# A change to a kernel

A Trainium2 kernel in raw Bass. Each change is traced through the code before it is run; then its result is given, and at the end why.

## The inputs

From the reference program:

~~~python
D_MODEL = 2048
BATCH = 1
SEQ = 256
DEPTH = 1
DEC_BATCH = 8
DEC_SEQ = 8
PAST_LEN = 2048
PAGE_SIZE = 128
A_WIDTH = D_MODEL // 4
A_GROUPS = 4
A_DIM = A_WIDTH // A_GROUPS
CHUNK = 128
B_WIDTH = D_MODEL // 2
B_HEAD_DIM = 64
B_HEADS = B_WIDTH // B_HEAD_DIM
M_WIDTH = D_MODEL // 4
M_HEADS = 4
M_HEAD_DIM = M_WIDTH // M_HEADS
N_MEM = 256
DILATIONS = ((128, 1), (512, 4), (2048, 16))
WINDOW_MAX = 2048
N_BUCKETS = 32
MAX_DISTANCE = 2048
N_GROUPS = 4
EXPERTS_PER_GROUP = 8
N_EXPERTS = N_GROUPS * EXPERTS_PER_GROUP
TOP_K = 2
EXPERT_FF = D_MODEL // 8
IN_COLS = 2 * A_WIDTH + 3 * B_WIDTH + M_WIDTH
EPS = 1e-6
kernel_name = "hybrid_gmlp_dilated_memory_hmoe_step"
_drawn_inputs = setup_inputs
def setup_inputs(seed: int = 0) -> dict:
    key = jax.random.key(seed)
    ks = jax.random.split(key, 32)
    f32 = jnp.float32
    def nrm(k, shape, scale=1.0):
        return jax.random.normal(k, shape, f32) * scale
    def gain(k, shape):
        return 1.0 + 0.01 * jax.random.normal(k, shape, f32)
    wb = min(WINDOW_MAX, PAST_LEN)
    dsc = D_MODEL ** -0.5
    return {
        "x_prompt": nrm(ks[0], (BATCH, SEQ, D_MODEL)),
        "x_sample": nrm(ks[1], (DEC_BATCH, DEC_SEQ, D_MODEL)),
        "mem_prompt": nrm(ks[2], (BATCH, N_MEM, D_MODEL)),
        "cache_win_k": nrm(ks[3], (DEPTH, DEC_BATCH, wb, B_HEADS, B_HEAD_DIM)),
        "cache_win_v": nrm(ks[4], (DEPTH, DEC_BATCH, wb, B_HEADS, B_HEAD_DIM)),
        "cache_mem_k": nrm(ks[5], (DEPTH, DEC_BATCH, N_MEM, M_HEADS, M_HEAD_DIM)),
        "cache_mem_v": nrm(ks[6], (DEPTH, DEC_BATCH, N_MEM, M_HEADS, M_HEAD_DIM)),
        "rel_bias": nrm(ks[7], (N_BUCKETS, B_HEADS), 0.2),
        "g_mix": gain(ks[8], (DEPTH, D_MODEL)),
        "w_in": nrm(ks[9], (DEPTH, D_MODEL, IN_COLS), dsc),
        "g_av": gain(ks[10], (DEPTH, A_GROUPS, A_DIM)),
        "w_s": nrm(ks[11], (DEPTH, A_GROUPS, CHUNK, CHUNK), CHUNK ** -0.5),
        "b_s": nrm(ks[12], (DEPTH, A_GROUPS, CHUNK), 0.1),
        "g_qb": gain(ks[13], (DEPTH, B_HEAD_DIM)),
        "g_kb": gain(ks[14], (DEPTH, B_HEAD_DIM)),
        "g_qm": gain(ks[15], (DEPTH, M_HEAD_DIM)),
        "g_km": gain(ks[16], (DEPTH, M_HEAD_DIM)),
        "g_mem": gain(ks[17], (DEPTH, D_MODEL)),
        "w_mem_kv": nrm(ks[18], (DEPTH, D_MODEL, 2 * M_WIDTH), dsc),
        "w_out": nrm(ks[19], (DEPTH, D_MODEL, D_MODEL), dsc),
        "g_ffn": gain(ks[20], (DEPTH, D_MODEL)),
        "w_router_group": nrm(ks[21], (DEPTH, D_MODEL, N_GROUPS), dsc),
        "w_router_expert": nrm(ks[22], (DEPTH, N_GROUPS, D_MODEL, EXPERTS_PER_GROUP), dsc),
        "w_gate": nrm(ks[23], (DEPTH, N_EXPERTS, D_MODEL, EXPERT_FF), dsc),
        "w_up": nrm(ks[24], (DEPTH, N_EXPERTS, D_MODEL, EXPERT_FF), dsc),
        "w_down": nrm(ks[25], (DEPTH, N_EXPERTS, EXPERT_FF, D_MODEL), EXPERT_FF ** -0.5),
    }
def setup_inputs(seed=0):
    import zlib
    import numpy as np
    out = dict(_drawn_inputs(seed))
    spreads = {}
    factors = {'g_mix': 3.21,
     'g_av': 4.063,
     'g_qb': 8.0,
     'g_kb': 5.852,
     'g_qm': 8.0,
     'g_km': 5.476,
     'g_mem': 5.628}
    for name, (base, spread) in spreads.items():
        noise = np.random.default_rng([zlib.crc32(name.encode()), seed]).standard_normal(out[name].shape)
        drawn = base * np.exp(spread * noise) if base else spread * noise
        out[name] = __import__('jax').numpy.asarray(drawn.astype(out[name].dtype))
    for name, factor in factors.items():
        out[name] = (out[name] * factor).astype(out[name].dtype)
    return out
~~~

## The kernel

This version passes the check below. Parts that the changes do not touch are left out, as marked.

~~~python
import math
from contextlib import ExitStack
import numpy as np
import concourse.bass as bass
from concourse import mybir
F32 = mybir.dt.float32
U32 = mybir.dt.uint32
I32 = mybir.dt.int32
ALU = mybir.AluOpType
ACT = mybir.ActivationFunctionType
X = mybir.AxisListType.X
ds = bass.ds
P = 128
D = 2048
KT = D // P
# ... lines 16 to 18 left out
ROWS = [(0, 128), (128, 128), (256, 64)]
H, DH = 16, 64
HP = H // 2
# ... lines 22 to 24 left out
EPS = 1e-6
NEG = -1e30
COLS = 512
QTR = 4
K4 = KT // QTR
SLOTS_W = 3
HALF = COLS // 2
NCHUNK = 9
X_V, X_QM, X_VA, X_U = (2, 5), 6, 7, 8
HOME = (0, 1, 2, 0, 1, 3, 0, 1, 2)
Z_QK, Z_KQ, Z_V, Z_QM, Z_VA, Z_U = 0, 1, (2, 3), 0, 1, 2
H2 = HP // 2
UNITS_M, UNITS_X = 4 * QTR, NCHUNK * QTR * 3
# ... lines 38 to 48 stand in the diff
    for n, at in enumerate(START):
        if at <= s < at + 7:
            return n, s - at
    return None, None
KEYS_A, KEYS_B = 512, 768
KEYS = KEYS_A + KEYS_B
VT = KEYS // P
NKEY = KEYS + NSAMPLE
DIST0 = PAST + NQ - 1
TABLE = 2560
# ... lines 59 to 86 left out
def hybrid_step(nc, x_rows, mem_rows, x_t, mem_t, w_proj, w_o, kc, vc, mkc, mvc, cst_d, gv_d,
                relb_d, onehot_d, w_gu, w_dn, mst_d, o_y, o_k, o_v, o_va, o_mk, o_mv,
                bias_d, bias_q_d):
    with ExitStack() as ctx:
# ... lines 91 to 96 left out
        stat = sb("stat", [P, 256])
# ... lines 98 to 100 left out
        ps = ctx.enter_context(nc.psum_tensor("ps", [P, 8, 512], F32))
# ... lines 102 to 117 left out
        A_KV = A_T + 4 * 2 * HALF
# ... lines 119 to 122 left out
        A_Y = 27648
        A_H = A_Y + KT * NT
        A_Z = A_H
        A_N2 = A_H + 3 * D
        A_SC = A_N2
# ... lines 128 to 133 left out
        A_S = A_N2 + 3 * D
# ... lines 135 to 148 left out
        xst = area(A_KV + 4096, 2, D)
        mk = area(A_SP, 2, COLS)
        table = area(A_SC, TABLE)[0:H, :]
        onehot = area(A_Y + 1280, TABLE)[0:33, :]
        relb = area(A_Y + 1280 + TABLE, H)[0:33, :]
# ... lines 154 to 177 left out
        fresh = area(A_S + D + 512, 4, HALF)
# ... lines 179 to 184 left out
        def down(u):
            return area(A_R[slot(u)], 2, D)
        hres = area(A_H, 3, D)
        yres = area(A_N2, 3, D)
# ... lines 189 to 192 left out
        squares = area(A_S + D, COLS)
        y4 = area(A_S + D, D)
        assert A_S + 2 * D == ARENA and A_N2 + 2 * PIECE == A_S + D
# ... lines 196 to 206 left out
        actT = field(stat, 184, 2, SLOTS)
# ... lines 208 to 225 left out
        R0 = A_S + D
# ... lines 227 to 254 left out
        assert NMORE * 32 <= 848 and 1452 + NMORE + 96 <= D
        s_gain, s_cst, s_gv, s_relb = sem("s_gain"), sem("s_cst"), sem("s_gv"), sem("s_relb")
        s_xst = [sem(f"s_xst{i}") for i in range(2)]
# ... lines 258 to 263 left out
        w_mixed, mix_used, first_copied, products_added = sem("w_mixed"), sem("mix_used"), sem("first_copied"), sem("products_added")
        mem_mixed, x_mixed, y_mixed = sem("mem_mixed"), sem("x_mixed"), sem("y_mixed")
        dv, po = sem("dv"), sem("po")
        dset, mem_scaled, xt_scaled, sumsq, ms_ready, rs_ready = sem("dset"), sem("mem_scaled"), sem("xt_scaled"), sem("sumsq"), sem("ms_ready"), sem("rs_ready")
        tab_mm, tab_cp, tab_out, rows_out = sem("tab_mm"), sem("tab_cp"), sem("tab_out"), sem("rows_out")
# ... lines 269 to 296 left out
        NORM_X, NORM_MEM = 0, 3
        st_rs = stat[:, 8:16]
        st_n = stat[:, 16:64]
        st_nr = stat[:, 64:112]
        st_m = stat[:, 112:124]
        st_l = stat[:, 124:136]
        st_r = stat[:, 136:148]
        st_hq = stat[:, 160:172]
        st_h = stat[:, 148:151]
        st_part, st_sums = stat[:, 176:179], stat[:, 180:183]
        PART = (slice(0, 512), slice(512, 1024), slice(1024, NKEY))
        st_hr = stat[:, 152:155]
# ... lines 309 to 322 left out
        def _(sp):
# ... lines 324 to 340 left out
            for n in range(2):
                sp.dma_start(xst[:, n], mem_rows[n * P:(n + 1) * P, :]).then_inc(s_xst[n], 16)
# ... lines 343 to 347 left out
                k = slice(q * K4, (q + 1) * K4)
                sp.dma_start(xT[:, k], x_t[:, k]).then_inc(s_xt[q], 16)
            sp.wait_ge(unit_done, 4)
            weights(4)
            x_columns(0)
            sp.wait_ge(unit_done, 6)
            weights(5)
            def x_tile(n):
                r0, m = ROWS[n]
                sp.wait_ge(sumsq, n + 1)
# ... lines 358 to 376 stand in the diff
                sp.dma_start(bias_p[p % 2], bass.AP(tensor=bias_d.tensor, offset=p * 2 * TABLE + DIST0 - 255,
                                                    ap=[[1, P], [TABLE, 2], [1, 256]])).then_inc(bp_loaded[p % 2], 16)
            def sample_bias(f):
                for j in range(2):
                    rows = bias_q_d[64 * f:64 * f + 64]
                    sp.dma_start(bias_s[64 * j:64 * j + 64, 0:PAST], rows[:, 0:PAST]).then_inc(bs_loaded[f], 16)
                    sp.dma_start(bias_s[64 * j:64 * j + 64, PAST + 56:PAST + 64], rows[:, PAST:PAST + NQ]).then_inc(bs_loaded[f], 16)
            def keys(n, j):
                if n:
                    sp.wait_ge(spv_mm, 3 * n - 2 + j)
                a = HP * sum(KEYS_P[:j])
                sp.dma_start(kp[j], kc[n, :, a:a + HP * KEYS_P[j]]).then_inc(kv_loaded[j], 16)
            def values(n, j):
                sp.wait_ge(s_mm, 3 * n + j + 1)
                a = HP * sum(KEYS_P[:j])
                sp.dma_start(vp[j], vc[n, :, a:a + HP * KEYS_P[j]]).then_inc(kv_loaded[j], 16)
            for s in range(UNITS_X):
                if s % 3 == 2:
# ... lines 395 to 409 stand in the diff
                if n is not None and i >= 4 and n + 1 < NUNIT:
                    keys(n + 1, i - 4)
                for p, at in enumerate(PAIR_AT[:-2]):
                    if s == at + 2:
                        window_bias(p + 2)
                if s == START[3] + 3:
                    sp.wait_ge(s_used, 12)
                    sample_bias(1)
                if s == START[7] + 4:
# ... lines 419 to 437 left out
            for n, (r0, m) in enumerate(ROWS):
# ... lines 439 to 482 left out
            for t, (r0, m) in enumerate(ROWS):
# ... lines 484 to 491 left out
        def _(pe):
            mm, tr = nc.tensor.matmul, nc.tensor.transpose
            def unit(i, bank, t, src, kq, first, final):
                pe.wait_ge(w_loaded[i % SLOTS_W], w_count(i))
                r0, m = ROWS[t]
                for k in range(K4):
                    kt = kq * K4 + k
                    last = mm(ps[:, bank + t, :], src[:, kt, r0:r0 + m], wring[:, i % SLOTS_W, k, :],
                              start=first and k == 0, stop=final and k == K4 - 1)
                last.then_inc(unit_done, 1)
            def small_unit(i, bank, col, src, kq, first, final):
                pe.wait_ge(w_loaded[i % SLOTS_W], w_count(i))
                for k in range(K4):
                    kt = kq * K4 + k
                    for j in range(2):
                        last = mm(ps[64 * j:64 * j + 64, bank, col:col + HALF], src[:, kt, NPROMPT:NT],
# ... lines 508 to 510 left out
            def product(v, j, left, right, first, opens, final):
                for a in range(2):
                    last = mm(psum[:, regions(v)[j - 1]], left[a], right[:, a], start=first and opens and a == 0,
# ... lines 514 to 541 left out
            for k in range(K4):
                pe.wait_ge(w_first[k], 16)
                pe.wait_ge(mem_scaled, k + 1)
                for t in range(2):
                    last = mm(ps[:, t, :], memT[:, k, t * P:(t + 1) * P], wring[:, 0, k, :], start=k == 0, stop=False)
                    if k == K4 - 1:
                        last.then_inc(unit_done, 1)
            for i in range(1, 2 * QTR):
                if i < QTR:
                    pe.wait_ge(mem_scaled, K4 + i)
                    for t in range(2):
                        unit(i, 0, t, memT, i, False, i == QTR - 1)
                else:
                    q = i % QTR
                    pe.wait_ge(mem_mixed, q + 1)
                    plain_products(i, 0, memT, q, mem_mix, q == 0, q == QTR - 1)
                    if q == 0:
                        pe.wait_ge(tab_cp, 4)
# ... lines 560 to 569 stand in the diff
                kind, w = n // 4, n % 4
                pe.wait_ge(normed, (1, 2, 3, 4, 5, 6)[kind])
                if n == 0:
                    pe.wait_ge(z_ready, 4)
                if n == 12:
                    pe.wait_ge(y_used, 4)
                if n == 20:
                    pe.wait_ge(y_used, 8)
                if n >= 2:
                    pe.wait_ge(tr_used, n - 1)
                for t, (r0, m) in enumerate(ROWS[:2] if kind == 0 else ROWS):
# ... lines 581 to 584 left out
                    if kind in (1, 3) and m == P:
                        last = mm(ps[:, 3 + n % 2, r0:r0 + m], src, c("flip"), start=True, stop=True)
# ... lines 587 to 589 left out
            def pair_scores(p):
# ... lines 591 to 595 left out
                mm(ps[:, 3, 0:128], qT[lo, hp, 0:128], kT[lo, hp, 0:128], start=True, stop=True)
                mm(ps[:, 4, 0:128], qT[hi, hp, 0:128], kT[hi, hp, 0:128], start=True, stop=True)
                mm(ps[:, 3, 128:384], qT[lo, hp, 128:256], kT[lo, hp, 0:256], start=True, stop=True).then_inc(sc_mm, 1)
                mm(ps[:, 4, 128:384], qT[hi, hp, 128:256], kT[hi, hp, 0:256], start=True, stop=True).then_inc(sc_mm, 1)
            def pair_turn(p):
                pe.wait_ge(sc_read, 2 * p + 2)
                for k in range(2):
                    pe.wait_ge(p_ready, 2 * p + k + 1)
                    for a in range(0, 384, 128):
                        last = mm(ps[:, 3 + k, a:a + 128], sc_p[k][:, a:a + 128], c("flip"), start=True, stop=True)
                    last.then_inc(pt_mm, 1)
            def pair_values(p):
# ... lines 608 to 614 left out
                mm(ps[lo, 3, 0:256], v(0, 0), sc_p[0][:, 0:256], start=True, stop=False, skip_group_check=True)
                mm(ps[hi, 3, 0:256], v(1, 0), sc_p[1][:, 0:256], start=True, stop=False, skip_group_check=True)
                mm(ps[lo, 3, 128:256], v(0, 1), sc_p[0][:, 256:384], start=False, stop=True, skip_group_check=True)
                mm(ps[hi, 3, 128:256], v(1, 1), sc_p[1][:, 256:384], start=False, stop=True, skip_group_check=True).then_inc(pv_mm, 1)
            def mhead_scores(g):
                if g == 0:
                    pe.wait_ge(tr_used, 24)
                else:
                    pe.wait_ge(sc_read, H + g)
                mm(ps[:, 3, 0:256], qmT[:, g, 0:128], mkT[:, g, :], start=True, stop=True)
                mm(ps[:, 3, 256:512], qmT[:, g, 128:256], mkT[:, g, :], start=True, stop=True).then_inc(sc_mm, 1)
            def mhead_turn(g):
                pe.wait_ge(p_ready, H + g + 1)
# ... lines 628 to 633 left out
            def mhead_values(g):
                pe.wait_ge(pt_ready, H + g + 1)
                pt = sc_p[g % 3]
                mm(ps[:, 4, 0:256], mv[:, 0, g * DG:(g + 1) * DG], pt[:, 0:256], start=True, stop=False)
                mm(ps[:, 4, 0:256], mv[:, 1, g * DG:(g + 1) * DG], pt[:, 256:512], start=False, stop=True).then_inc(pv_mm, 1)
            def qk(n, j):
# ... lines 640 to 649 left out
                for half in range(2):
                    for g in range(4):
                        e = 2 * g + half
                        last = mm(ps[32 * g:32 * g + 32, 6, 0:w], qpad[:, e * 128 + 32 * g:e * 128 + 32 * g + 32],
                                  kp[j][:, e, :], start=half == 0, stop=half == 1)
                if j == 2:
                    for half in range(2):
                        for g in range(4):
                            e = 2 * g + half
                            last = mm(ps[32 * g:32 * g + 32, 6, w:w + NSAMPLE], qpad[:, e * 128 + 32 * g:e * 128 + 32 * g + 32],
# ... lines 660 to 668 left out
            def pv(n, j):
# ... lines 670 to 675 left out
                for t in range(4 * j, min(4 * j + 4, 11)):
                    for g in range(4):
# ... lines 678 to 681 left out
                        last = mm(ps[32 * g:32 * g + 32, 5, 0:256], pt_s[0:w, t, 32 * g:32 * g + 32], v, start=t == 0, stop=t == VT)
                last.then_inc(spv_mm, 1)
            def fold(n):
                pe.wait_ge(s_masked, n + 1)
                for j in range(2):
                    last = mm(ps[:, 5, 256 + 32 * j:288 + 32 * j], y_s[:, j * 128:(j + 1) * 128], c("wsel"), start=True, stop=True)
                last.then_inc(fold_mm, 1)
            def memory_scores(r):
# ... lines 690 to 692 left out
                for h in range(G):
                    for b in range(4):
                        last = mm(ps[32 * b:32 * b + 32, 6, 0:256], qmpad[:, b * 160 + h * 32:b * 160 + h * 32 + 32],
# ... lines 696 to 702 left out
            def memory_values(r):
# ... lines 704 to 706 left out
                for t in range(2):
                    for b in range(4):
                        last = mm(ps[32 * b:32 * b + 32, 5, :], pt_m[:, r, t, 32 * b:32 * b + 32], mvb[:, b, t, :],
                                  start=t == 0, stop=t == 1)
                last.then_inc(mpv_mm, 1)
            def memory_fold(r):
                pe.wait_ge(m_masked, r + 1)
                for h in range(G):
                    last = mm(ps[:, 5, 32 * h:32 * h + 32], y_m[:, h * 128:(h + 1) * 128], c("msel"), start=True, stop=True)
                last.then_inc(mfold_mm, 1)
            def gate_products(g):
                if g == 0:
                    pe.wait_ge(normed, 7)
                    pe.wait_ge(sc_read, H + G)
                    pe.wait_ge(pt_ready, H + G)
# ... lines 722 to 726 left out
                for t in range(2):
                    mm(ps[:, 3 + g, t * 128:(t + 1) * 128], wst[:, g, :], z[:, Z_VA, t, cols], start=True, stop=True)
                mm(ps[0:64, 3 + g, 256:384], wsbd[0:64, g, :], z[0:64, Z_VA, 2, cols], start=True, stop=True).then_inc(gate_mm, 1)
            def gate_turn(g):
                pe.wait_ge(gated, g + 1)
                for t, (r0, m) in enumerate(ROWS):
                    last = tr(ps[:, 3 + g, r0:r0 + m], z[0:m, Z_U, t, g * DG:(g + 1) * DG], ident[0:m, 0:m])
                last.then_inc(gate_tr, 1)
            for s in range(UNITS_X):
# ... lines 736 to 747 left out
                for p, at in enumerate(PAIR_AT):
                    if s == at + 3:
                        pair_values(p)
                for p, at in enumerate(PAIR_AT):
                    if s == at:
                        pair_scores(p)
                for g, at in enumerate(MHEAD_AT):
# ... lines 755 to 780 left out
                if GATE_AT <= s < GATE_AT + G:
                    gate_products(s - GATE_AT)
                for g, at in enumerate(MHEAD_AT):
                    if s == at + 2:
                        mhead_values(g)
                for g, at in enumerate(MHEAD_AT):
                    if s == at + 1:
                        mhead_turn(g)
                for p, at in enumerate(PAIR_AT):
                    if s == at + 2:
                        pair_turn(p)
                for k, at in enumerate(TURN_AT):
                    if s == at:
                        turn(k)
            def turn_n2(ch, t):
                r0, m = ROWS[t]
# ... lines 797 to 801 left out
            def route_sums(ch, a, b):
                pe.wait_ge(wr_ready, 1)
                pe.wait_ge(n2T_ready, 3 * ch + (3 if b == NT else 2))
                for k in range(4):
                    kt = 4 * ch + k
                    last = mm(ps[0:36, 6, a:b], wr[:, kt, :], n2T[:, ch % 2, k, a:b], start=kt == 0, stop=kt == KT - 1 and b == NT)
# ... lines 808 to 846 left out
            def keep_busy(n):
                for _ in range(n):
                    mm(ps[:, 5, :], ident, hres[:, 0, 0:512], start=True, stop=True)
            keep_busy(3)
            pe.wait_ge(onehots, 1)
            mm(ps[:, 3, 0:96], c("ltri"), asum.rearrange("p t e -> p (t e)"), start=True, stop=False, skip_group_check=True)
            pe.wait_ge(onehots, 2)
            mm(ps[:, 3, 32:96], c("ones"), acc[:, 0:2].rearrange("p t e -> p (t e)"), start=False, stop=True, skip_group_check=True)
            mm(ps[:, 4, 0:32], c("ones"), acc[:, 2], start=True, stop=True).then_inc(ranks, 1)
            keep_busy(2)
            def gather(s, made):
                pe.wait_ge(p_made, made)
                for t, (_, m) in enumerate(ROWS):
                    for j in range(4):
                        last = mm(ps[32 * j:32 * j + 32, 1, :], pm[0:m, t, 32 * s:32 * s + 32],
# ... lines 862 to 870 left out
            def experts(i, first, final):
                for s in range(BODY):
                    b = s % BATCH
                    pe.wait_ge(xgT_ready, i * BODY + (s + 1))
                    for h in range(2):
                        loaded(i, first, 3 * s + h)
                        w = gate_up(3 * s + h if first else 3 * s + h + 3 * BODY)
                        for k in range(KT // 2):
                            kt = KT // 2 * h + k
                            g = 32 * (kt % 4)
                            last = mm(ps[g:g + 32, 0, :], xgT[:, s % 2, kt, :], w[:, k, :],
# ... lines 882 to 886 left out
                    for f in range(4):
                        last = mm(ps[:, 2, 32 * f:32 * f + 32], part[:, 128 * f:128 * f + 128], sel, start=True, stop=True)
# ... lines 889 to 893 left out
                    for j in range(2):
                        for g in range(4):
                            last = mm(ps[32 * g:32 * g + 32, 3, :], actT[:, j, :], w[:, j, 512 * g:512 * g + 512],
# ... lines 897 to 902 left out
                    for t, (r0, m) in enumerate(ROWS):
# ... lines 904 to 907 left out
                    for t in range(2):
                        for n in range(4):
                            if t:
                                pe.wait_ge(added[0], i * 8 + (4 * half + n + 1))
                            mm(ps[:, 4 + n, :], pwT[:, t * P:(t + 1) * P], y4[:, 512 * n:512 * n + 512],
                               start=True, stop=True).then_inc(comb_mm, 1)
                    for n in range(2):
                        pe.wait_ge(added[1], i * 8 + (4 * half + n + 1))
                        for j in range(2):
                            last = mm(ps[64 * j:64 * j + 64, 4 + n, :], pwT[:, 2 * P:NT], y4[:, 1024 * n + 512 * j:1024 * n + 512 * j + 512],
# ... lines 918 to 927 left out
        def _(act):
            copy = nc.scalar.copy
            def memory_quarter(q):
                k = slice(q * K4, (q + 1) * K4)
                act.dma_start(memT[:, k], mem_t[:, k]).then_inc(s_memt[q], 16)
            for k in range(K4):
                act.dma_start(memT[:, k], mem_t[:, k]).then_inc(m_first[k], 16)
            act.wait_ge(m_first[1], 16)
            memory_quarter(1)
            act.wait_ge(m_first[3], 16)
# ... lines 938 to 948 stand in the diff
                nc.scalar.activation(mk[:, t], ps[:, t, :], ACT.Copy, scale=st_rs[:, NORM_MEM + t:NORM_MEM + t + 1]).then_inc(z_ready, 1)
            def first_product(v, last_unit, out):
                act.wait_ge(unit_done, last_unit)
                r = regions(v)[0]
                copy(out[:, 0:4:3], psum[:, r:r + 1].to_broadcast([P, 2, HALF])).then_inc(first_copied, 1)
            first_product(0, UNITS_M - 1, quarters(mv))
# ... lines 955 to 960 stand in the diff
                    act.wait_ge(products_added, 4 * (1 + ch) + 3 + t)
                    nc.scalar.activation(z[:, HOME[ch], t], z[:, HOME[ch], t], f,
                                         scale=st_rs[:, NORM_X + t:NORM_X + t + 1]).then_inc(z_ready, 1)
                act.wait_ge(products_added, 4 * (1 + ch) + 4)
                for j in range(2):
                    last = nc.scalar.activation(z[0:64, HOME[ch], 2, HALF * j:HALF * j + HALF], ps[64 * j:64 * j + 64, 7, HALF:COLS], f,
                                                scale=st_rs[64 * j:64 * j + 64, NORM_X + 2:NORM_X + 3])
                last.then_inc(z_ready, 1)
            def evict_first(ch):
# ... lines 970 to 978 left out
            def turned(n):
                kind, w = n // 4, n % 4
                act.wait_ge(tr_done, n + 1)
                if n == 0:
                    act.wait_ge(tab_cp, TABLE // 512)
# ... lines 984 to 989 left out
            def head_exp(h):
# ... lines 991 to 994 left out
                nc.scalar.activation(sc_p[b][:, 0:w0], sc_p[b][:, 0:w0], ACT.Exp, bias=m[:, 0:1], accum_out=l[:, 0:1])
                nc.scalar.activation(sc_p[b][:, w0:w], sc_p[b][:, w0:w], ACT.Exp, bias=m[:, 1:2],
                                     accum_out=l[:, 1:2]).then_inc(exp_done, 1)
            def head_turned(h):
                w = 384 if h < H else 512
                act.wait_ge(pt_mm, h + 1)
                copy(sc_p[place(h)[0]][:, 0:w], ps[:, 3 + h % 2 if h < H else 4, 0:w]).then_inc(pt_ready, 1)
            def sample_exp(n):
                act.wait_ge(smx, n + 1)
                for j in range(3):
                    nc.scalar.activation(sc_s[:, PART[j]], sc_s[:, PART[j]], ACT.Exp, bias=st_m[:, 10:11],
                                         accum_out=st_sums[:, j:j + 1]).then_inc(sexp, 1)
# ... lines 1007 to 1013 left out
                    copy(pt_s[:, 8:10], ps[:, 6, 0:256].rearrange("p (t n) -> p t n", t=2))
                    copy(pt_s[0:64, 10], ps[0:64, 6, 256:384]).then_inc(spt_ready, 1)
            def memory_exp(r):
                act.wait_ge(mmx, r + 1)
                nc.scalar.activation(p_m[:, r], ps[:, 6, 0:256], ACT.Exp, bias=st_m[:, 6 + r:7 + r], scale=S_MEM,
                                     accum_out=st_l[:, 6 + r:7 + r]).then_inc(mexp, 1)
            def memory_copy(r):
                act.wait_ge(mpt_mm, r + 1)
                copy(pt_m[:, r], ps[:, 6, 0:256].rearrange("p (t n) -> p t n", t=2)).then_inc(mpt_ready, 1)
# ... lines 1023 to 1028 stand in the diff
                if n is not None and 3 <= i <= 5:
                    sample_turned(n, i - 3)
                for p, at in enumerate(PAIR_AT):
                    if s == at:
                        head_exp(2 * p)
                        head_exp(2 * p + 1)
                for g, at in enumerate(MHEAD_AT):
                    if s == at:
                        head_exp(H + g)
                if n is not None and i == 2:
# ... lines 1039 to 1043 left out
                for p, at in enumerate(PAIR_AT):
# ... lines 1045 to 1047 left out
                for g, at in enumerate(MHEAD_AT):
                    if s == at + 1:
                        head_turned(H + g)
                for k, at in enumerate(TURN_AT):
# ... lines 1052 to 1056 left out
            def square(ch, t):
                m = ROWS[t][1]
                act.wait_ge(h_ready, 3 * ch + t + 1)
                act.wait_ge(sumsq, 5 + 3 * ch + t)
                nc.scalar.activation(squares[0:m, :], hres[0:m, t, ch * COLS:(ch + 1) * COLS], ACT.Square,
                                     accum_out=st_hq[0:m, 3 * ch + t:3 * ch + t + 1]).then_inc(sumsq, 1)
            def turned_n2(ch, t):
                r0, m = ROWS[t]
# ... lines 1065 to 1106 left out
        def _(dve):
            link = Steps(dve, dv)
            V = nc.vector
            V.memset(stat[:, :], 1.0).then_inc(dset, 1)
# ... lines 1111 to 1113 left out
            for k in range(K4):
                dve.wait_ge(m_first[k], 16)
                V.tensor_tensor(memT[:, k], memT[:, k], c("gmem")[:, k:k + 1].to_broadcast([P, NMEM]), ALU.mult).then_inc(mem_scaled, 1)
            for q in range(1, QTR):
                dve.wait_ge(s_memt[q], 16)
                part = memT[:, q * K4:(q + 1) * K4]
                V.tensor_tensor(part, part, c("gmem")[:, q * K4:(q + 1) * K4].unsqueeze(2).to_broadcast([P, K4, NMEM]),
                                ALU.mult).then_inc(mem_scaled, 1)
# ... lines 1122 to 1159 left out
                V.tensor_tensor(out[:, 1:3], out[:, 3:4].to_broadcast([P, 2, HALF]), psum[:, r[4]:r[6] + 1:r[6] - r[4]], ALU.add).then_inc(products_added, 1)
                dve.wait_ge(products_added, 4 * v + 2)
                V.tensor_tensor(out[:, 1:4:2], out[:, 1:3], psum[:, r[2]:r[4] + 1:r[4] - r[2]], ALU.add).then_inc(products_added, 1)
            def add_fourth(v, out):
                dve.wait_ge(products_added, 4 * v + 3)
                dve.wait_ge(unit_done, mixed_unit(4 * v + 7) + (v > 0))
                r = regions(v)
                V.tensor_tensor(out[:, 2], out[:, 2], psum[:, r[3]], ALU.add).then_inc(products_added, 1)
            for q in range(QTR):
                dve.wait_ge(mem_scaled, K4 + q if q else K4)
# ... lines 1170 to 1177 stand in the diff
                V.tensor_tensor(part, part, c("gmix")[:, q * K4:(q + 1) * K4].unsqueeze(2).to_broadcast([P, K4, NT]),
                                ALU.mult).then_inc(xt_scaled, 1)
                dve.wait_ge(xt_scaled, q + 1)
                mix_tokens(xT, x_mix, q, x_mixed)
            mix_weights(5)
            x_quarter(0)
# ... lines 1184 to 1191 stand in the diff
            mix_weights(8)
            x_quarter(3)
            state = {"n": 1}
            norms = [(mk, 8, DG, "km", z[:, 3, 0:2], 4),
                     (z[:, Z_QK], 24, DH, "qb", z[:, 3], 4 + 3),
                     (z[:, Z_KQ], 24, DH, "kb", z[:, 3], 4 + 6),
                     (z[:, Z_QK], 24, DH, "qb", z[:, 3], 4 + 12),
                     (z[:, Z_KQ], 24, DH, "kb", z[:, 3], 4 + 15),
                     (z[:, Z_QM], 12, DG, "qm", z[:, 2], 4 + 21),
                     (z[:, Z_VA], 12, DG, "av", z[:, 2], 4 + 24)]
            def squares_of(k):
# ... lines 1203 to 1210 left out
                V.tensor_tensor(scratch, src, src, ALU.mult).then_inc(squared, 1)
            def sums_of(k):
                _, groups, e, _, scratch, _ = norms[k]
                dve.wait_ge(squared, k + 1)
                link(V.tensor_reduce(st_n[:, 0:groups], scratch.rearrange("p n (h e) -> p (n h) e", e=e), X, ALU.add))
                V.tensor_scalar(st_n[:, 0:groups], st_n[:, 0:groups], 1.0 / e, EPS, ALU.mult, ALU.add).then_inc(ms_ready, 1)
                state["n"] += 1
            def scale_by_root(k):
                src, groups, e, _, _, _ = norms[k]
                dve.wait_ge(rs_ready, state["n"])
                hh = COLS // e
                for t in range(src.shape[1]):
                    v = src[:, t].rearrange("p (h e) -> p h e", e=e)
                    last = V.tensor_tensor(v, v, st_nr[:, t * hh:(t + 1) * hh].unsqueeze(2).to_broadcast([P, hh, e]), ALU.mult)
                last.then_inc(rooted, 1)
            def scale_by_gain(k):
# ... lines 1227 to 1232 left out
                for t in range(src.shape[1]):
# ... lines 1234 to 1238 left out
                    last = V.tensor_tensor(v, v, gb, ALU.mult)
                last.then_inc(normed, 1)
            def head_max(h):
# ... lines 1242 to 1245 left out
                if h < H:
# ... lines 1247 to 1249 left out
                    V.scalar_tensor_tensor(sc_p[b][:, 0:128], ps[:, 3 + b, 0:128], S_WIN, bias[:, 128:256], ALU.mult, ALU.add)
                    last = V.scalar_tensor_tensor(sc_p[b][:, 128:384], ps[:, 3 + b, 128:384], S_WIN, bias, ALU.mult, ALU.add)
                else:
                    last = V.tensor_scalar(sc_p[b][:, :], ps[:, 3, :], S_MEM, None, ALU.mult)
# ... lines 1254 to 1257 left out
            def head_share(h):
# ... lines 1259 to 1261 left out
                V.tensor_scalar(sc_p[b][:, 0:w0], sc_p[b][:, 0:w0], st_r[:, 2 * b:2 * b + 1], None, ALU.mult)
                V.tensor_scalar(sc_p[b][:, w0:w], sc_p[b][:, w0:w], st_r[:, 2 * b + 1:2 * b + 2], None, ALU.mult).then_inc(p_ready, 1)
# ... lines 1264 to 1278 left out
            def soften(n, j):
# ... lines 1280 to 1287 left out
                if j == 0:
                    last = V.scalar_tensor_tensor(sc_s[:, 0:512], ps[:, 6, :], S_WIN, bias_s[:, 1536:2048], ALU.mult, ALU.add)
                if j == 1:
                    last = V.scalar_tensor_tensor(sc_s[:, 512:1024].rearrange("p (m s) -> p m s", s=8), ps[:, 6, :].rearrange("p (m s) -> p m s", s=8),
                                                  S_WIN, bB[:, 0:64], ALU.mult, ALU.add)
                if j == 2:
                    V.scalar_tensor_tensor(sc_s[:, 1024:1280].rearrange("p (m s) -> p m s", s=8), ps[:, 6, 0:256].rearrange("p (m s) -> p m s", s=8),
                                           S_WIN, bB[:, 64:96], ALU.mult, ALU.add)
                    for k in range(2):
                        rows, at = slice(64 * k, 64 * k + 64), PAST + 56 - 8 * (2 * (n % 4) + k)
                        last = V.scalar_tensor_tensor(sc_s[rows, 1280:1344], ps[rows, 6, 256:320], S_WIN, bias_s[rows, at:at + NSAMPLE],
                                                      ALU.mult, ALU.add)
# ... lines 1300 to 1310 left out
            def sample_mask(n):
                dve.wait_ge(srec, n + 1)
                dve.wait_ge(spv_mm, 3 * n + 3)
                V.scalar_tensor_tensor(y_s, ps[:, 5, 0:256], st_r[:, 10:11], c("wmask"), ALU.mult, ALU.mult).then_inc(s_masked, 1)
# ... lines 1315 to 1332 left out
            def memory_max(r):
                dve.wait_ge(msc_mm, r + 1)
                link(V.tensor_reduce(st_m[:, 8 + r:9 + r], ps[:, 6, 0:256], X, ALU.max))
                V.tensor_scalar(st_m[:, 6 + r:7 + r], st_m[:, 8 + r:9 + r], -S_MEM, None, ALU.mult).then_inc(mmx, 1)
            def memory_mask(r):
# ... lines 1338 to 1340 left out
                V.scalar_tensor_tensor(y_m, ps[:, 5, :], st_r[:, 6 + r:7 + r], c("mmask"), ALU.mult, ALU.mult).then_inc(m_masked, 1)
# ... lines 1342 to 1345 left out
            def gate(g):
                cols = slice(g * DG, (g + 1) * DG)
                dve.wait_ge(gate_mm, g + 1)
                V.scalar_tensor_tensor(z[:, Z_U, 0:2, cols], ps[:, 3 + g, 0:256].rearrange("p (t n) -> p t n", t=2),
                                       c("bs")[:, g:g + 1], z[:, Z_U, 0:2, cols], ALU.add, ALU.mult)
                V.scalar_tensor_tensor(z[0:64, Z_U, 2, cols], ps[0:64, 3 + g, 256:384],
                                       c("bss", 64)[:, g:g + 1], z[0:64, Z_U, 2, cols], ALU.add, ALU.mult).then_inc(gated, 1)
            dve.wait_ge(s_cst, 32)
            for s in range(UNITS_X):
# ... lines 1355 to 1359 left out
                for p, at in enumerate(PAIR_AT):
# ... lines 1361 to 1363 left out
                for g, at in enumerate(MHEAD_AT):
                    if s == at + 1:
                        head_share(H + g)
                if n is not None and i == 3:
                    sample_rec(n)
                for p, at in enumerate(PAIR_AT):
# ... lines 1370 to 1372 left out
                for g, at in enumerate(MHEAD_AT):
                    if s == at:
                        head_max(H + g)
# ... lines 1376 to 1394 left out
                for p, at in enumerate(PAIR_AT):
                    if s == at + 3:
                        head_out(p)
                for g, at in enumerate(MHEAD_AT):
                    if s == at + 2:
                        head_out(HP + g)
                for u in range(NUNIT):
                    if s == START[u] - 1:
                        pad_q(u)
                if s == MEM_AT - 1:
                    memory_pad(0)
                if s in (99, 101, 103):
                    dve.wait_ge(y_used, HP + G if s == 103 else HP)
                    if s == 99:
# ... lines 1409 to 1414 stand in the diff
                    mix_second(9 + s // 3)
                for k, at in enumerate(NORM_AT):
                    if s == at:
                        squares_of(k)
                    if s == at + 1:
                        sums_of(k)
                    if s == at + 3:
                        scale_by_root(k)
                    if s == at + 4:
# ... lines 1424 to 1427 left out
            for ch in range(3):
                for q in range(QTR):
# ... lines 1430 to 1437 left out
                    if ch == 0 and q == 2:
                        dve.wait_ge(gate_tr, G)
                        V.memset(lgT[:, NT:3 * P], 0.0).then_inc(dset, 1)
                        V.tensor_tensor(wr, wr, c("gff").unsqueeze(2).to_broadcast([P, KT, 36]), ALU.mult).then_inc(wr_ready, 1)
# ... lines 1442 to 1452 left out
            for t, (_, m) in enumerate(ROWS):
# ... lines 1454 to 1459 left out
            dve.wait_ge(sumsq, 5 + 12)
            link(V.tensor_reduce(st_h, st_hq.rearrange("p (c t) -> p t c", t=3), X, ALU.add))
            V.tensor_scalar(st_h, st_h, 1.0 / D, EPS, ALU.mult, ALU.add).then_inc(ms_ready, 1)
            state["n"] += 1
# ... lines 1464 to 1480 left out
            link(V.scalar_tensor_tensor(prod, goh.unsqueeze(3).to_broadcast([P, 3, 4, 8]), -3e38,
                                        lg[:, :, 4:36].rearrange("p t (g e) -> p t g e", g=4), ALU.mult, ALU.add))
# ... lines 1483 to 1498 left out
            V.tensor_scalar(eid32, eid, float(SLOTS), 1.0, ALU.mult, ALU.add)
# ... lines 1500 to 1505 left out
            def scale_rows(a, b):
                return V.tensor_tensor(pm[:, :, a:b], pm[:, :, a:b], st_hr[:, 0:3].unsqueeze(2).to_broadcast([P, 3, b - a]), ALU.mult)
            def scale_columns(k):
                return V.tensor_tensor(xgT[:, k], xgT[:, k], c("gx").unsqueeze(2).to_broadcast([P, KT, SLOTS]), ALU.mult)
            dve.wait_ge(ranks, 1)
            link(V.tensor_tensor(pick, moh, ps[:, 3, 0:96].rearrange("p (t e) -> p t e", t=3).unsqueeze(1).to_broadcast([P, 2, 3, 32]), ALU.mult))
            link(V.tensor_reduce(rankf, pick, X, ALU.add))
            V.tensor_scalar(late, rankf, float(SLOTS), 4096.0, ALU.is_ge, ALU.mult)
# ... lines 1514 to 1516 left out
            dve.wait_ge(rs_ready, state["n"])
# ... lines 1518 to 1526 left out
            V.tensor_scalar(cntf[:, 0:1], incl[:, 31:32], 1.0 / BODY, NEXP // BODY - 1 + 0.5 - 0.5 / BODY, ALU.mult, ALU.add)
            link(V.tensor_tensor(base, incl, more, ALU.subtract))
            V.tensor_copy(cnt_i[:, 0:1], cntf[:, 0:1]).then_inc(routed, 1)
            link(V.tensor_tensor(pickb, moh, base.unsqueeze(1).unsqueeze(1).to_broadcast([P, 2, 3, 32]), ALU.mult))
# ... lines 1531 to 1539 left out
            link(V.tensor_tensor(blkf, blkf, geq[:, :, :, 0:1], ALU.mult))
            link(V.tensor_tensor(blkf, blkf, eid, ALU.add))
            link(V.tensor_tensor(blkf, blkf, fullf, ALU.subtract))
            link(V.scalar_tensor_tensor(posf, blkf, float(SLOTS), rankf, ALU.mult, ALU.add))
            link(V.tensor_scalar(sid, posf, 1.0, None, ALU.add))
            link(V.tensor_tensor(w1p, top[:, :, 1:2], top[:, :, 0:1], ALU.subtract))
            V.tensor_tensor(dd, w1p, st_hr[:, 0:3].unsqueeze(2), ALU.mult).then_inc(route_d, 1)
# ... lines 1547 to 1554 left out
            link(V.tensor_tensor(wk[:, 1], dd, wk[:, 0], ALU.mult))
            def experts(i, first, final):
                for s in range(BODY):
# ... lines 1558 to 1565 left out
                    V.tensor_tensor(actT, sg.rearrange("p (j n) -> p j n", j=2), ps[:, 2, 64:128].rearrange("p (j n) -> p j n", j=2),
                                    ALU.mult).then_inc(act_ready, 1)
                    if b == 1:
                        V.tensor_tensor(own, own, wk.to_broadcast([P, 2, 3, P]), ALU.mult).then_inc(scaled, 1)
# ... lines 1570 to 1604 left out
        def _(pool):
# ... lines 1606 to 1608 left out
            pool.dma_start(relb[:, :], relb_d).then_inc(s_relb, 16)
            pool.dma_start(onehot[:, :], onehot_d).then_inc(s_relb, 16)
            pool.wait_ge(po, 1)
            pool.wait_ge(tab_cp, TABLE // 512)
            pool.dma_start(bias_d, table[:, :]).then_inc(tab_out, 16)
            def rsqrt(n, out, in_):
                pool.wait_ge(ms_ready, n)
                g.tensor_tensor(out, in_, nhalf[:, 0:in_.shape[1]], ALU.pow).then_inc(rs_ready, 1)
                pool.wait_ge(rs_ready, n)
            def store_k(f):
                cols = slice(f * 512, (f + 1) * 512)
                pool.dma_start(o_k[0:256, cols].rearrange("(t p) n -> p t n", p=P), z[:, Z_KQ, 0:2, :]).then_inc(st_k[f], 16)
                pool.dma_start(o_k[256:320, cols], z[0:64, Z_KQ, 2, :]).then_inc(st_k[f], 16)
            def store_v(f):
# ... lines 1623 to 1629 stand in the diff
            pool.wait_ge(unit_done, UNITS_M)
            g.memset(z[64:128, 0:2, 2, :], 0.0).then_inc(po, 1)
            pool.wait_ge(po, 2)
            pool.wait_ge(z_ready, 4)
            pool.dma_start(o_mv.rearrange("(t p) n -> p t n", p=P), mv).then_inc(st_mem, 16)
# ... lines 1635 to 1658 stand in the diff
    df = np.maximum(d, 1).astype(np.float32)
    large = exact + (np.log(df / np.float32(exact)) / np.float32(math.log(2048 / exact)) * np.float32(16)).astype(np.int32)
    return np.where(d < exact, d, np.minimum(large, 31))
def constants():
    dist = DIST0 - np.arange(TABLE)
    count = sum(((dist >= 0) & (dist <= w) & (dist % dl == 0)).astype(int) for w, dl in ((128, 1), (512, 4), (2048, 16)))
    onehot = np.zeros((33, TABLE), np.float32)
    onehot[distance_bucket(dist), np.arange(TABLE)] = 1
    onehot[32] = np.where(count > 0, np.log(np.maximum(count, 1)), NEG)
    c = {n: np.zeros((P, w), np.float32) for n, (_, w) in CST.items()}
# ... lines 1669 to 1683 left out
    return onehot, c, m
def kernel(**inputs):
# ... lines 1686 to 1688 left out
    onehot, c, mst = constants()
    x = np.concatenate([a["x_prompt"].reshape(NPROMPT, D), a["x_sample"].reshape(NSAMPLE, D)])
    mem = a["mem_prompt"].reshape(NMEM, D)
# ... lines 1692 to 1699 left out
    def reached(cache):
        late = cache[:, PAST - KEYS_A:]
        early = cache[:, 0:PAST - KEYS_A].reshape(NBATCH, 96, 16, H, DH)[:, :, 0:8].reshape(NBATCH, KEYS_B, H, DH)
# ... lines 1703 to 1726 left out
    relb = np.concatenate([a["rel_bias"], np.ones((1, H), np.float32)])
    w_gu = np.concatenate([a["w_gate"][0], a["w_up"][0]], axis=2).reshape(NEXP, 4, KT, 32, 2 * FF).transpose(0, 1, 3, 2, 4)
    w_gu = w_gu.reshape(NEXP, P, KT, 2 * FF)
    w_dn = a["w_down"][0].reshape(NEXP, 2, P, D).transpose(0, 2, 1, 3)
    ins = {
        "x_rows": x, "mem_rows": mem, "x_t": columns(x), "mem_t": columns(mem), "w_proj": w_proj, "w_o": w_o,
        "kc": kc, "vc": vc, "mkc": mkc, "mvc": mvc, "cst_d": np.concatenate([c[n] for n in CST], axis=1),
        "gv_d": gv, "relb_d": relb, "onehot_d": onehot, "w_gu": w_gu, "w_dn": w_dn,
        "mst_d": mst,
    }
    outs = {"o_y": (NT, D), "o_k": (NT, 1024), "o_v": (NT, 1024), "o_va": (192, 512), "o_mk": (NMEM, 512), "o_mv": (NMEM, 512)}
    scratch = {"bias_d": ((H, TABLE), F32), "bias_q_d": ((P, PAST + NQ), F32)}
# ... lines 1739 to 1750 left out
    return (y[0:256].reshape(1, 256, D), y[256:].reshape(NBATCH, NQ, D),
            k[0:256].reshape(1, 1, 256, H, DH), v[0:256].reshape(1, 1, 256, H, DH),
            va[0:128].reshape(1, 1, 128, G, DG), r["o_mk"].reshape(1, 1, NMEM, G, DG), r["o_mv"].reshape(1, 1, NMEM, G, DG),
            k[256:].reshape(1, NBATCH, NQ, H, DH), v[256:].reshape(1, NBATCH, NQ, H, DH),
            va[128:].reshape(1, NBATCH, NQ, G, DG))
~~~

## The check

Each version is built for the chip and then run in the instruction-level simulator with its race detector on. The run must end, and the outputs must be finite and agree with the reference within bounds. A version can fail by a data race, a semaphore race, a deadlock, NaN or inf, wrong values, a read of memory that it has not written, or a refusal by the build. The simulator fills memory that was never written with NaN and refuses most reads of bytes that still belong to an earlier tile.

## Change 1, to the kernel above

~~~diff
--- before.py
+++ after.py
@@ -38,11 +38,11 @@
 NUNIT = NBATCH
 START = (34, 42, 50, 58, 66, 73, 80, 87)
 MEM_AT = 94
-GATE_AT = 102
+GATE_AT = 104
 PAIR_AT = (37, 41, 45, 49, 71, 75, 79, 83)
-MHEAD_AT = (92, 94, 96, 98)
+MHEAD_AT = (93, 95, 97, 99)
 NORM_AT = (4, 13, 25, 49, 61, 85, 97)
-TURN_AT = [10, 11, 12, 13, 19, 20, 21, 22, 30, 31, 32, 33, 61, 61, 62, 62, 66, 66, 67, 67, 90, 90, 91, 91]
+TURN_AT = [10, 11, 12, 13, 19, 20, 21, 22, 30, 31, 32, 33, 61, 61, 62, 62, 66, 66, 67, 67, 91, 91, 92, 92]
 def place(h):
     return (h % 2, 128, 384) if h < H else ((h - H) % 3, 256, 512)
 def sample_step(s):
@@ -358,19 +358,18 @@
                 sp.dma_start(xst[0:m, n % 2], x_rows[r0:r0 + m, :]).then_inc(s_xst[n % 2], 16)
                 if m < P:
                     sp.dma_start(xst[m:2 * m, n % 2], x_rows[r0:r0 + m, :]).then_inc(s_xst[n % 2], 16)
-            x_tile(0)
-            x_tile(1)
             x_columns(1)
             sp.wait_ge(unit_done, 8)
             weights(6)
             x_columns(2)
             x_columns(3)
-            x_tile(2)
             for i in (7, 8, 9, 10):
                 sp.wait_ge(unit_done, 2 * (i - 2))
                 weights(i)
                 if i == 7:
                     sp.dma_start(gv[:, :], gv_d.partition_broadcast(P)).then_inc(s_gv, 16)
+            x_tile(0)
+            x_tile(1)
             def window_bias(p):
                 if p >= 2:
                     sp.wait_ge(sc_read, 2 * (p - 1))
@@ -395,15 +394,16 @@
                     sp.wait_ge(unit_done, UNITS_M + s + 1)
                     weights(11 + s // 3)
                 if s == 5:
+                    x_tile(2)
                     sp.wait_ge(tab_out, 16)
                     window_bias(0)
                     window_bias(1)
                     sp.wait_ge(rows_out, 16 * NQ)
                     sp.wait_ge(dset, 2)
                     sample_bias(0)
-                if s in (8, 11, 14):
+                if s in (11, 14, 17):
                     sp.wait_ge(sumsq, 5)
-                    keys(0, s // 3 - 2)
+                    keys(0, s // 3 - 3)
                 n, i = sample_step(s)
                 if n is not None and i <= 2:
                     values(n, i)
@@ -560,10 +560,10 @@
                     mixed_products(i, 0, memT, q, mem_mix, q == 0, q == QTR - 1)
                 if i == QTR - 1:
                     pe.wait_ge(s_relb, 32)
-                    for n in range(TABLE // 512):
-                        if n >= 2:
-                            pe.wait_ge(tab_cp, n - 1)
-                        mm(ps[0:H, 6 + n % 2, :], relb[:, :], onehot[:, n * 512:(n + 1) * 512], start=True, stop=True).then_inc(tab_mm, 1)
+                    for n in range(4):
+                        last = mm(ps[32 * n:32 * n + H, 6, :], relb[:, :], onehot[:, n * 512:(n + 1) * 512], start=True, stop=True)
+                    last.then_inc(tab_mm, 1)
+                    mm(ps[0:H, 7, :], relb[:, :], onehot[:, 4 * 512:TABLE], start=True, stop=True).then_inc(tab_mm, 1)
             pe.wait_ge(s_cst, 32)
             pe.wait_ge(tab_cp, TABLE // 512)
             def turn(n):
@@ -938,11 +938,12 @@
             memory_quarter(2)
             act.wait_ge(s_memt[1], 16)
             memory_quarter(3)
-            tiles = [(P, NORM_MEM), (P, NORM_MEM + 1)] + [(P, NORM_X + t) for t in range(len(ROWS))]
+            def tile_sums(n, col):
+                act.wait_ge(s_xst[n % 2], 16 * (n // 2 + 1 + (n == 4)))
+                nc.scalar.activation(xst[:, n % 2], xst[:, n % 2], ACT.Square, accum_out=stat[:, col:col + 1]).then_inc(sumsq, 1)
             act.wait_ge(dset, 1)
-            for n, (m, col) in enumerate(tiles):
-                act.wait_ge(s_xst[n % 2], 16 * (n // 2 + 1 + (n == 4)))
-                nc.scalar.activation(xst[0:m, n % 2], xst[0:m, n % 2], ACT.Square, accum_out=stat[0:m, col:col + 1]).then_inc(sumsq, 1)
+            for n in range(2):
+                tile_sums(n, NORM_MEM + n)
             act.wait_ge(rs_ready, 1)
             for t in range(2):
                 act.wait_ge(unit_done, 6 + t + 1)
@@ -955,6 +956,8 @@
             for t in range(2):
                 act.wait_ge(products_added, 3 + t)
                 nc.scalar.activation(mv[:, t], mv[:, t], ACT.Copy, scale=st_rs[:, NORM_MEM + t:NORM_MEM + t + 1]).then_inc(z_ready, 1)
+            for t in range(3):
+                tile_sums(2 + t, NORM_X + t)
             def evict(ch):
                 f = ACT.Gelu if ch in (X_VA, X_U) else ACT.Copy
                 for t in range(2):
@@ -1023,6 +1026,8 @@
             for s in range(UNITS_X):
                 if s % 12 == 10:
                     evict_first(s // 12)
+                if s == 11:
+                    act.wait_ge(rs_ready, 3)
                 if s % 12 == 11:
                     evict(s // 12)
                 n, i = sample_step(s)
@@ -1170,8 +1175,9 @@
                 mix_tokens(memT, mem_mix, q, mem_mixed)
             mix_weights(4)
             for n in range(TABLE // 512):
-                dve.wait_ge(tab_mm, n + 1)
-                V.tensor_copy(table[:, n * 512:(n + 1) * 512], ps[0:H, 6 + n % 2, :]).then_inc(tab_cp, 1)
+                dve.wait_ge(tab_mm, 1 + n // 4)
+                g = 32 * (n % 4)
+                V.tensor_copy(table[:, n * 512:(n + 1) * 512], ps[g:g + H, 6 + n // 4, :]).then_inc(tab_cp, 1)
             def x_quarter(q):
                 dve.wait_ge(s_xt[q], 16)
                 part = xT[:, q * K4:(q + 1) * K4]
@@ -1184,8 +1190,9 @@
             mix_weights(6)
             x_quarter(1)
             mix_weights(7)
-            dve.wait_ge(sumsq, 5)
-            V.tensor_scalar(stat[:, 0:5], stat[:, 0:5], 1.0 / D, EPS, ALU.mult, ALU.add).then_inc(ms_ready, 1)
+            mem_sums = stat[:, NORM_MEM:NORM_MEM + 2]
+            dve.wait_ge(sumsq, 2)
+            V.tensor_scalar(mem_sums, mem_sums, 1.0 / D, EPS, ALU.mult, ALU.add).then_inc(ms_ready, 1)
             x_quarter(2)
             add_products(0, quarters(mv))
             add_fourth(0, quarters(mv))
@@ -1409,6 +1416,11 @@
                         dve.wait_ge(msc_mm, 2)
                         dve.wait_ge(spv_mm, 24)
                     mix_tokens(yT, y_mix, (s - 97) // 2, y_mixed)
+                if s == 9:
+                    x_sums = stat[:, NORM_X:NORM_X + 3]
+                    dve.wait_ge(sumsq, 5)
+                    V.tensor_scalar(x_sums, x_sums, 1.0 / D, EPS, ALU.mult, ALU.add).then_inc(ms_ready, 1)
+                    state["n"] += 1
                 if s % 3 == 1:
                     mix_first(9 + s // 3)
                 if s % 3 == 2:
@@ -1623,7 +1635,7 @@
                 cols = slice(f * 512, (f + 1) * 512)
                 pool.dma_start(o_v[0:256, cols].rearrange("(t p) n -> p t n", p=P), z[:, Z_V[f], 0:2, :]).then_inc(st_v[f], 16)
                 pool.dma_start(o_v[256:320, cols], z[0:64, Z_V[f], 2, :]).then_inc(st_v[f], 16)
-            rsqrt(1, st_rs[:, 0:5], stat[:, 0:5])
+            rsqrt(1, st_rs[:, NORM_MEM:NORM_MEM + 2], stat[:, NORM_MEM:NORM_MEM + 2])
             for q in range(NQ):
                 pool.dma_start(bias_q_d.rearrange("(h q) n -> h q n", q=NQ)[:, q, :],
                                table[:, DIST0 - PAST - q:DIST0 - q + NQ]).then_inc(rows_out, 16)
@@ -1635,24 +1647,25 @@
             rsqrt(2, st_nr[:, 0:8], st_n[:, 0:8])
             pool.wait_ge(normed, 1)
             pool.dma_start(o_mk.rearrange("(t p) n -> p t n", p=P), mk).then_inc(st_mem, 16)
-            rsqrt(3, st_nr[:, 0:24], st_n[:, 0:24])
+            rsqrt(3, st_rs[:, NORM_X:NORM_X + 3], stat[:, NORM_X:NORM_X + 3])
             rsqrt(4, st_nr[:, 0:24], st_n[:, 0:24])
+            rsqrt(5, st_nr[:, 0:24], st_n[:, 0:24])
             pool.wait_ge(normed, 3)
             store_k(0)
             pool.wait_ge(z_ready, 4 + 9)
             store_v(0)
-            rsqrt(5, st_nr[:, 0:24], st_n[:, 0:24])
             rsqrt(6, st_nr[:, 0:24], st_n[:, 0:24])
+            rsqrt(7, st_nr[:, 0:24], st_n[:, 0:24])
             pool.wait_ge(normed, 5)
             store_k(1)
             pool.wait_ge(z_ready, 4 + 18)
             store_v(1)
-            rsqrt(7, st_nr[:, 0:12], st_n[:, 0:12])
             rsqrt(8, st_nr[:, 0:12], st_n[:, 0:12])
+            rsqrt(9, st_nr[:, 0:12], st_n[:, 0:12])
             pool.wait_ge(normed, 7)
             pool.dma_start(o_va[0:128, :], z[:, Z_VA, 1, :]).then_inc(st_va, 16)
             pool.dma_start(o_va[128:192, :], z[0:64, Z_VA, 2, :]).then_inc(st_va, 16)
-            rsqrt(9, st_hr[:, 0:3], st_h[:, 0:3])
+            rsqrt(10, st_hr[:, 0:3], st_h[:, 0:3])
 def distance_bucket(dist):
     d = np.maximum(dist, 0)
     exact = 16
~~~

### Trace

1. Hunks in order.
- Constants: `GATE_AT` 102→104, `MHEAD_AT` +1, the last four `TURN_AT` entries +1.
- SP: `x_tile(0)`, `x_tile(1)` go after `weights(10)`, `x_tile(2)` goes to s=5, and `keys(0, ·)` goes to s=11, 14, 17. They touch `xst`, `s_xst`, `sumsq`, `kv_loaded`.
- PE: table products go four to bank 6 (partitions 0, 32, 64, 96) and one to bank 7. `tab_mm` now totals 2.
- ACT: `tile_sums` is split, two memory tiles early and three x tiles after `mv`. `rs_ready` 3 is awaited at s=11.
- DVE: table copies read the new places. Memory sums wait `sumsq` 2; x sums move to s=9 with `state["n"] += 1`.
- Pool: `rsqrt` is renumbered 1 to 10.

2. Constants. Gate products now run at s=104..107, inside `range(UNITS_X)` with 108 steps. Would a later gate step fall off the loop? `gate(g)` needs `z[:, Z_U]`, whose chunk 8 is evicted by ACT at s=107 (`s % 12 == 11`), so the gate itself belongs to the end of the loop or beyond; its call sits in left-out lines. Gate products wait `normed` 7, whose gain step is at s=101. Memory heads: scores 93..99, turns 94..100, values 95..101. `head_out(HP+3)` on DVE is at s=101, ahead of the `y_used, HP + G` wait at s=103. `mhead_scores(0)` at 93 waits `tr_used` 24, and turns 20..23 are issued at 91, 91, 92, 92, the same distance as before. Scores at a step with s%12=11 already occur for pairs at 71 and 83. No cycle appears.

3. SP and `xst` counts. Memory tiles give 16 on each `s_xst`. x tile 0 brings `s_xst[0]` to 32, tile 1 brings `s_xst[1]` to 32, and tile 2 with two DMAs brings `s_xst[0]` to 64. `tile_sums` waits 16*(n//2+1+(n==4)): 16, 16, 32, 32, 64. Equal. `x_tile(2)` waits `sumsq` 3, which is the last reader of `xst[:, 0]`. Tile 2 fills rows m to 2m too, so a full-height Square reads written rows.

4. Does ACT block for ever in `tile_sums(4)`? SP reaches s=5 after `unit_done` 16+6=22. PE steps 0..5 belong to chunk 0, whose first eviction on ACT is at s=10, so the visible lines need nothing later from ACT. `mv` scaling on ACT precedes x tiles and needs `rs_ready` 1, now only memory sums. DVE waits `sumsq` 5 at s=9, after its mixing for earlier units. The path advances.

5. `keys(0, j)`: 11//3-3=0, 14//3-3=1, 17//3-3=2, each after `sumsq` 5, so `kp` over the `xst` area is guarded. `sample_bias(0)` waits `rows_out`, which formerly followed `rsqrt(1)` and therefore `sumsq` 5; now it follows only `sumsq` 2. Whether `bias_s` shares bytes with `xst` is in left-out lines, so nothing rests on it.

6. Root numbering. `ms_ready`: memory 1, `sums_of(0)` at s=5 gives 2, x sums at s=9 give 3, `sums_of(1)` at s=14 gives 4, then 26→5, 50→6, 62→7, 86→8, 98→9, and head 10. Pool issues 2 (8 columns), 3 (x), 4..7 (24), 8 and 9 (12), 10 (`st_hr`). `scale_by_root(0)` at s=7 waits 2, before the s=9 increment. ACT's `rs_ready` 3 at s=11 precedes `evict(0)`, which is the first reader of the x roots. Columns 0:3 and 3:5 of `stat` do not meet. Consistent.

7. Table products: is the placement legal? Each output starts in a quadrant and has 16 rows. The Trainium skill's page on PSUM says that `first_mm` clears a bank per written quadrant, so four `start=True` products in separate quadrants of bank 6 do not disturb one another. The TensorE page allows column tiles at 0/32/64/96, and matmuls complete in order, so one increment on `last` covers all four. DVE waits 1 + n//4: 1 for n=0..3, 2 for n=4. The copies read `ps[g:g+H, 6 + n // 4]`: bank 6 for n=0..3, bank 7 for n=4. Values are right.

8. Who reuses those banks? An unchanged line in the PE unit loop, at q == 0 (i=4), reads:
`pe.wait_ge(tab_cp, 4)`
followed by `mixed_products(i, 0, memT, q, ...)`. Before the change copy n read bank 6 + n%2: copies 0, 2, 4 bank 6 and copies 1, 3 bank 7. Count 4 therefore meant bank 7 free and bank 6 possibly still read by copy 4. A version that passes with count 4 can have the mixed products write bank 7, but not bank 6 on that wait. The wait's value is exactly that of bank 7's last reader in the old layout; elsewhere the changed version awaits all copies as `TABLE // 512`.

9. After the change copies 0..3 read bank 6 and copy 4 alone reads bank 7. Count 4 now frees bank 6, while bank 7 is freed only at count 5. Does another wait cover copy 4? DVE's order is `mix_tokens` for memory, `mix_weights(4)`, the five copies, then x_quarter(0) and `mix_weights(5)`. Unit 4 needs `mem_mixed` 1 and mixed weights of unit 4, both made before the copies. The full wait `tab_cp, TABLE // 512` comes only after the memory unit loop. Nothing visible orders copy 4's read of `ps[0:16, 7, :]` before the mixed products.

10. Are the mixed products really in bank 7? `regions(v)` is left out. The visible support: seven half-bank regions; x chunks keep 3, 4, 5 and 6 for heads and samples and use the right half of 7 for small rows, so the left half of 7 is the natural seventh region; and the wait of 4 has a purpose only for bank 7 in the old layout. If so, PE writes bank 7 right after copy 3 while DVE starts copy 4 on the same bank in partitions 0-15. The PSUM page calls a TensorE write beside a VectorE read of one bank and quadrant a collision, and part of the table's last 512 columns could be overwritten as well.

11. Weighing. Counts, roots and `xst` reuse close on printed lines. The fault met first is the stale `tab_cp` 4 against the swapped bank assignment, early in the kernel and not dependent on data. The remaining doubt is the unseen `regions(0)`; the `bias_s` overlap is only possible. The forecast is a data race on PSUM bank 7 between the last table copy and a mixed product.

Verdict before the run: it fails with a data race (chance of passing: 24 in 100).

### Result

The version failed with a data race.

~~~text
PsumBankConflict: PSUM bank conflict (core 0): PE WRITE(ps) and the earlier DVE READ(ps) both use PSUM bank 7, partitions 0-31, and nothing orders them: the earlier instruction is DVE instruction #35 and engine PE is only synchronized with DVE instructions through #34.
Prior Instruction I-6233 : DVE TensorCopy wait:S[tab_mm]>=2 out=[dt.float32@arena_set+40960:[[49152, 16], [1, 512]]] in=[dt.float32@ps_set+3584:[[4096, 16], [1, 512]]]  update:S[tab_cp]++1
Current Instruction I-1025 :  PE Matmult wait:S[w_mixed]>=4 out=[dt.float32@ps_set+3584:[[4096, 128], [1, 256]]] in=[dt.float32@arena_set+7680:[[49152, 128], [1, 256]], dt.float32@arena_set+8576:[[49152, 128], [1, 128]]] start_tensor_calc=True stop_tensor_calc=False tile_size=(128, 128) tile_position=(0, 0) 
~~~

## Trying a fix

Step 9 found it. DVE instruction #35, the copy out of `ps_set+3584` that makes `tab_cp` 5, reads bank 7, while PE's mixed product that waits `w_mixed` 4 writes it, synchronized only through #34 by `pe.wait_ge(tab_cp, 4)`. The wait has to count all five copies.

~~~diff
--- before.py
+++ after.py
@@ -557,5 +557,5 @@
                     plain_products(i, 0, memT, q, mem_mix, q == 0, q == QTR - 1)
                     if q == 0:
-                        pe.wait_ge(tab_cp, 4)
+                        pe.wait_ge(tab_cp, TABLE // 512)
                     mixed_products(i, 0, memT, q, mem_mix, q == 0, q == QTR - 1)
                 if i == QTR - 1:
~~~

Count 5 arrives with the copy that reads bank 7, so the first mixed product follows both banks' last table reader. No cycle opens: both `tab_mm` increments come at unit 3, and the copies need nothing from unit 4. The remaining risk is a fault hidden so far: `xst` now lives longer, and `sample_bias(0)` is no longer behind `sumsq` 5, with the places of `bias_s` and `bias_p` left out. The counts of roots close, so passing is more likely. Chance of passing: 72 in 100.

The patched version passed the check.

The pass confirms that a wait for all five table copies closes the conflict with no deadlock; the patched version was not run on a chip. It is a cure: the new count is the one that includes the last reader of bank 7. Given up is only the overlap of the last copy with the mixed products; its overlap with the one that writes bank 7 was the fault. The printed lines show no second place to mend, and no hunk was tested alone.

## Why change 1 failed

The Trainium skill's PSUM page gives the deciding rule: a TensorE write and a VectorE read of one bank and quadrant at once raise `PSUM_COLLISION`, and colliding reads mostly return wrong data. In the old layout `6 + n % 2` sent copies 1 and 3 to bank 7, so a count of 4 had freed it. On a chip harm is possible when the two overlap (not run).

The trace in hindsight. Steps 8 to 10 decided it: a count of 4 against copy 4 alone in bank 7. The message settles the open doubt of step 10, which took the mixed products' bank from left-out lines: the PE write is in bank 7.

The totals of steps 3 and 6 recount correctly: 64 on `s_xst[0]`, ten `ms_ready` increments. Step 2 rested on left-out lines for `gate(g)`, and step 5 left the `bias_s` overlap open; the patched version keeps those lines and passed.

One detail of step 9 is false: after the five copies DVE runs `mix_weights(5)` and then `x_quarter(0)`, not the reverse. Both still follow the copies, so the conclusion of step 9 stands.

To carry over. When a change remaps which loop trip uses which PSUM bank, recheck every partial-count wait on that loop's semaphore: the count must still include the last reader of the bank and quadrants that the waiting engine writes next, unless another wait already orders that reader before the write.
